# A change to a kernel

A Trainium2 kernel in Tile. Each change is traced through the code before it is run; then its result is given, and at the end why.

## The inputs

From the reference program:

~~~python
D_MODEL = 2048
BATCH = 1
SEQ = 512
DEPTH = 1
N_META = 16
MIX_WIDTH = D_MODEL
SSM_WIDTH = MIX_WIDTH // 2
ATTN_WIDTH = MIX_WIDTH - SSM_WIDTH
SSM_GROUP_CH = 16
SSM_GROUPS = SSM_WIDTH // SSM_GROUP_CH
SSM_STATE = 64
ATTN_HEAD_DIM = 64
ATTN_HEADS = ATTN_WIDTH // ATTN_HEAD_DIM
Q_BLOCK = 128
D_FF = (11 * D_MODEL) // 4
CONV_W = 3
IN_PROJ = SSM_WIDTH + 3 * ATTN_WIDTH
RMS_EPS = 1e-6
DT_MIN = 1e-3
DT_MAX = 1e-1
kernel_name = "hymba_s5_stickbreak_convffn"
_first_inputs = setup_inputs
_narrow_inputs = setup_inputs
~~~

The reference program's inputs, by name, type and shape:

~~~text
x: float32 [1, 512, 2048]
meta_tokens: float32 [16, 2048]
norm_mix_g: float32 [1, 2048]
w_in: float32 [1, 2048, 4096]
ssm_lambda_re: float32 [1, 64, 64]
ssm_lambda_im: float32 [1, 64, 64]
ssm_log_dt: float32 [1, 64]
ssm_b_re: float32 [1, 64, 64, 16]
ssm_b_im: float32 [1, 64, 64, 16]
ssm_c_re: float32 [1, 64, 16, 64]
ssm_c_im: float32 [1, 64, 16, 64]
ssm_d: float32 [1, 64, 16]
w_glu: float32 [1, 1024, 1024]
b_glu: float32 [1, 1024]
g_ssm_out: float32 [1, 1024]
g_attn_out: float32 [1, 1024]
w_out: float32 [1, 2048, 2048]
norm_ffn_g: float32 [1, 2048]
w_up: float32 [1, 2048, 11264]
conv_w: float32 [1, 3, 11264]
conv_b: float32 [1, 11264]
w_down: float32 [1, 5632, 2048]
norm_final_g: float32 [2048]
~~~

## The kernel

This version passes the check below. Parts that the changes do not touch are left out, as marked.

~~~python
import math
from contextlib import ExitStack
import numpy as np
import concourse.bass as bass
import concourse.tile as tile
from concourse import mybir
from concourse._compat import with_exitstack
F32 = mybir.dt.float32
F32R = mybir.dt.float32r
BF16 = mybir.dt.bfloat16
I32 = mybir.dt.int32
U32 = mybir.dt.uint32
AF = mybir.ActivationFunctionType
ALU = mybir.AluOpType
PSUM = bass.MemoryType.PSUM
DRAM = bass.MemoryType.DRAM
P = 128
D = 2048
NM = 16
SEQ = 512
L = NM + SEQ
T0 = 14
LT = L - T0
KT = D // P
DFF = 5632
NF = DFF // P
EPS = 1e-6
NC4 = L // 4
NEG = -1.0e30
PERIOD = 1600.0
PERATT = 950.0
SLACK = 3
PERX = 1100.0
HOLD = True
MIR = 60
LAGS = (2, 4, 6)
V_GMIX, V_GSSM, V_GATT, V_GFFN, V_GFIN, V_BGLU, V_CB = 0, 16, 24, 32, 48, 64, 72
V_CW = V_CB + 2 * NF
V_N = V_CW + 6 * NF
ORD = [o for p in range(8) for o in (p, p + 8)]
PROD = ("11", "s1", "s2", "s4", "s3", "12", "22")
NEEDS = {"11": ("11",), "s1": ("s1",), "s2": (), "s4": ("12",), "s3": ("s3",), "12": ("12",), "22": ("22",)}
BLOCKS = {"11": ("11",), "12": ("12",), "22": ("22",), "s1": ("21", "22"), "s3": ("21", "11")}
SUMS = {"s2": ("s1", "11"), "s4": ("s2", "12")}
READS = {x: [n for n in SUMS if x in SUMS[n]] + ["split"] for x in PROD}
ND = 6
def build(tc, io, nslots=67, manual=True):
    nc = tc.nc
    ctx = ExitStack()
    with ctx:
        if manual:
            ctx.enter_context(tc.manual_schedule())
        cst = ctx.enter_context(tc.tile_pool(name="cst", bufs=1))
        wp = ctx.enter_context(tc.tile_pool(name="wp", bufs=3))
        sl = ctx.enter_context(tc.tile_pool(name="sl", bufs=nslots))
        psd = ctx.enter_context(tc.tile_pool(name="psd", bufs=3, space=PSUM))
        psz = ctx.enter_context(tc.tile_pool(name="psz", bufs=3, space=PSUM))
        psy = ctx.enter_context(tc.tile_pool(name="psy", bufs=2, space=PSUM))
        dram = ctx.enter_context(tc.tile_pool(name="dram", bufs=1, space=DRAM))
        phase = [None, None]
        def open_phase(name):
            if phase[0] is not None:
                phase[1].__exit__(None, None, None)
            phase[0] = None
            if name:
                phase[1] = tc.tile_pool(name=name, bufs=2)
                phase[0] = phase[1].__enter__()
        def small(shape, tag, dt=F32, bufs=1):
            uid[0] += 1
            return phase[0].tile(list(shape), dt, tag=tag, bufs=bufs, name=f"{tag}_{uid[0]}")
        V, S, G, PE = nc.vector, nc.scalar, nc.gpsimd, nc.tensor
        uid = [0]
        def slot(shape, dt=F32):
            uid[0] += 1
            return sl.tile(list(shape), dt, tag="s", name=f"s{uid[0]}")
        table = [None]
        def act(out, in_, func, **kw):
            if func in (AF.Exp, AF.Ln):
                if table[0] != "explog":
                    S.preload_act_table_set("natural_log_exp_and_others")
                table[0] = "explog"
            elif func not in (AF.Abs, AF.Square, AF.Copy, AF.Identity):
                table[0] = func
            S.activation(out, in_, func, **kw)
        def tt(e, out, a, b, op):
            e.tensor_tensor(out, a, b, op=op)
        def mul(e, out, a, b):
            e.tensor_tensor(out, a, b, op=ALU.mult)
        def add(e, out, a, b):
            e.tensor_tensor(out, a, b, op=ALU.add)
        def sub(e, out, a, b):
            e.tensor_tensor(out, a, b, op=ALU.subtract)
        vec = cst.tile([P, V_N], F32, name="vec")
        def vcol(off, j):
            return vec[:, off + j : off + j + 1]
        consts = cst.tile([P, 2, P], F32, name="consts")
        ident = consts[:, 0, :]
        ones = consts[:, 1, :]
        identb = cst.tile([P, P], BF16, name="identb")
        mask0 = cst.tile([P, P], BF16, name="mask0")
        mask = cst.tile([P, P], BF16, name="mask")
        mask5 = cst.tile([64, 16], F32, name="mask5")
        steady = cst.tile([P, L], F32, name="steady")
        epsc = cst.tile([P, 1], F32, name="epsc")
        def make_consts():
            G.memset(steady, 1.0)
            S.copy(identb, ident)
            for m, base in ((mask0, 12), (mask, 0)):
                t = slot([P, P])
                G.memset(t, 0.0)
                f = slot([P, P])
                G.affine_select(f, t, pattern=[[-1, P]], compare_op=ALU.is_ge, fill=NEG, base=base, channel_multiplier=1)
                S.copy(m, f)
            nc.sync.dma_start(mask5, io["mask5"])
# ... lines 115 to 135 left out
        def fetch(i):
            if not i < len(plan) or i in done or i in wraw:
                return
            if isinstance(plan[i], tuple):
                f, n = plan[i]
                g = group.setdefault(f, {})
                for blk in NEEDS[n]:
                    if blk in g:
                        continue
                    if blk[0] == "1":
                        g[blk] = wp.tile([P, 8, P], F32, tag="raw", name=f"wu{f}_{blk}")
                    elif blk == "s1":
                        g[blk] = phase[0].tile([P, 8, P], F32, tag="S", bufs=3, name=f"wu{f}_{blk}")
                    else:
                        g[blk] = phase[0].tile([P, 8, P], F32, tag="raw2", bufs=2, name=f"wu{f}_{blk}")
                    for r, k in enumerate(BLOCKS[blk]):
                        x = 8 * (int(k[1]) - 1)
                        src = io["w_up"][f if k[0] == "1" else NF + f][:, x : x + 8, :]
                        if r == 0:
                            nc.sync.dma_start(g[blk], src)
                        else:
                            nc.gpsimd.dma_start(g[blk], src, accum_op=ALU.add)
                return
            n = plan[i].shape[1]
            raw = wp.tile([P, 8, P], F32, tag="raw", name=f"wr{i}")
            for r in [slice(0, 3), slice(3, 8)] if i == 0 else [slice(0, n)]:
                nc.sync.dma_start(raw[:, r], plan[i][:, r])
            wraw[i] = raw
        def prep(i):
# ... lines 165 to 171 left out
            def total(a, b):
                uid[0] += 1
                t = phase[0].tile([P, 8, P], F32, tag="S", bufs=3, name=f"S{uid[0]}")
                add(V, t, a, b)
                return t
# ... lines 177 to 181 left out
        def used(f, x, by):
            left = group[f].setdefault("left", {k: set(v) for k, v in READS.items()})
            left[x].discard(by)
            if not left[x]:
                del group[f][x], left[x]
            if not left:
                del group[f]
        whi_of = {}
        def split_hi(i):
            if not i < len(plan) or i in done or i in whi_of:
                return
            prep(i)
            raw = ssum[i] if i in ssum else wraw[i]
            n = 8 if i in ssum else plan[i].shape[1]
            hi = wp.tile([P, 8, P], F32R, tag="whi", name=f"wh{i}")
            for r in [slice(0, 3), slice(3, 8)] if i == 0 else [slice(0, n)]:
                S.copy(hi[:, r], raw[:, r])
            whi_of[i] = hi
        def split_lo(i):
# ... lines 201 to 212 left out
            lo = wp.tile([P, 8, P], F32R, tag="wlo", name=f"wl{i}")
# ... lines 214 to 216 left out
        def split_w(i):
            if i < len(plan) and i not in done and i not in wsp:
                if i in resident:
                    fetch(i)
                    raw = wraw.pop(i)
                    done.add(i)
                    parts = ([], [])
                    for x in range(2):
                        hi, lo = slot([P, 4, P], F32R), slot([P, 4, P], F32R)
                        S.copy(hi, raw[:, 4 * x : 4 * x + 4, :])
                        sub(V, lo, raw[:, 4 * x : 4 * x + 4, :], hi.bitcast(F32))
                        for y in range(4):
                            parts[0].append(hi[:, y, :])
                            parts[1].append(lo[:, y, :])
                    wsp[i] = parts
                    return
                split_lo(i)
        def next_w():
            i = pos[0]
            pos[0] += 1
            split_w(i)
            split_w(i + 1)
            return wsp.pop(i)
        def ahead():
            split_w(pos[0] + 1)
            fetch(pos[0] + 2)
            fetch(pos[0] + 3)
        lanes = []
        credit = [0.0]
        period = [PERIOD]
        hold = [False]
        def step():
            for g in list(lanes[0]):
                if next(g, "end") == "end":
                    lanes[0].remove(g)
            if not lanes[0]:
                lanes.pop(0)
        def pulse(ns):
            if hold[0]:
                return
            credit[0] += ns
            while credit[0] >= period[0]:
                credit[0] -= period[0]
                if lanes:
                    step()
        def drain():
            while lanes:
                step()
        def mm3(ps, whi, wlo, xhi, xlo, start, stop, **kw):
            PE.matmul(ps, whi, xhi, start=start, stop=False, **kw)
            PE.matmul(ps, whi, xlo, start=False, stop=False, **kw)
            PE.matmul(ps, wlo, xhi, start=False, stop=stop, **kw)
        def bank(shape, pool=psd, tag="d"):
            uid[0] += 1
            return pool.tile(list(shape), F32, tag=tag, name=f"{tag}{uid[0]}")
        turn = [2]
        def dbank(shape):
            turn[0] += 1
            return bank(shape, psy, "y") if len(lanes) == 2 and turn[0] % 5 > 2 else bank(shape)
        def dense(kts, halves, evac, mid=None, cut=lambda x, a, b: x[:, a:b]):
            n = len(kts)
            widths = [int(np.prod(cut(kts[0][0], a, b).shape[1:])) for a, b in halves]
            pss = [dbank([P, x]) for x in widths]
            for k in range(0, n, 8):
                w = next_w()
                for i, (a, b) in enumerate(halves):
                    for j in range(8):
                        xh, xl = kts[k + j]
                        mm3(pss[i], w[0][:, j, :], w[1][:, j, :], cut(xh, a, b), cut(xl, a, b), k + j == 0, k + j == n - 1)
                        if j < 7:
                            pulse(1.4 * widths[i])
                    if i == 0:
                        ahead()
                    if mid:
                        mid(k, i)
                    if k + 8 >= n:
                        evac(pss[i], a, b)
        def rms(*args, **kw):
            for _ in rms_steps(*args, **kw):
                pass
        def rms_steps(out, acc, parts, width, pool=(psy, "y"), last=()):
            n = range(len(parts))
            lo = parts[0][0]
            v, y, t = [[x[:, a - lo : b - lo] for a, b in parts] for x in [slot([P, 528]) for _ in range(3)]]
            for i, (a, b) in enumerate(parts):
                ps = bank([P, b - a], *pool)
                PE.matmul(ps, ones, acc[:, a:b], start=True, stop=not last)
                for x in last:
                    PE.matmul(ps, ones, x, start=False, stop=x is last[-1])
                act(t[i], ps, AF.Ln, bias=epsc, scale=1.0 / width)
                V.tensor_scalar(v[i], ps, 1.0 / width, EPS, op0=ALU.mult, op1=ALU.add)
                ps = None
# ... lines 309 to 316 left out
            yield
            for i, (a, b) in enumerate(parts):
                V.scalar_tensor_tensor(out[:, a:b], t[i], 1.5, y[i], op0=ALU.add, op1=ALU.mult)
        def rstd_tile():
            uid[0] += 1
            return cst.tile([P, 528], F32, tag="rstd", bufs=2, name=f"rstd{uid[0]}")
        def acc_square(acc, first, x, n):
            if first:
                act(acc[:, :n], x, AF.Square)
            else:
                q = slot([P, 528])
                act(q[:, :n], x, AF.Square)
                add(G, acc[:, :n], acc[:, :n], q[:, :n])
        def split_high(x, g, n):
            hi, lo = slot([P, n], F32R), slot([P, n], F32R)
            S.mul(hi, x, g)
            return (hi, lo), (lo, x, g, hi)
        def split_low(lo, x, g, hi):
            V.scalar_tensor_tensor(lo, x, g, hi.bitcast(F32), op0=ALU.mult, op1=ALU.subtract)
        def split(x, g=None, n=528):
            hi = slot([P, n], F32R)
            lo = slot([P, n], F32R)
            if g is None:
                S.copy(hi, x)
                sub(V, lo, x, hi.bitcast(F32))
            else:
                S.mul(hi, x, g)
                V.scalar_tensor_tensor(lo, x, g, hi.bitcast(F32), op0=ALU.mult, op1=ALU.subtract)
            return hi, lo
        def ssm_params(sp):
            e = V
            prm = small([P, 3, 32], "prm")
            nc.scalar.dma_start(prm, io["prm"])
            bb = slot([P, 32, 16])
# ... lines 351 to 357 left out
            def new():
                return small([P, 32], "p", bufs=24)
            def ts(a, s1, o1, s2=None, o2=None):
                r = new()
                if o2 is None:
                    e.tensor_scalar(r, a, s1, None, op0=o1)
                else:
                    e.tensor_scalar(r, a, s1, s2, op0=o1, op1=o2)
                return r
            def t2(a, b, op):
                r = new()
                e.tensor_tensor(r, a, b, op=op)
                return r
            def stt(a, s, b, o1, o2):
                r = new()
                e.scalar_tensor_tensor(r, a, s, b, op0=o1, op1=o2)
                return r
            MAGIC = 12582912.0
            def rint(a, scale):
                r = ts(a, scale, ALU.mult, MAGIC, ALU.add)
                return ts(r, MAGIC, ALU.subtract)
# ... lines 379 to 392 left out
            M, A, SU = ALU.mult, ALU.add, ALU.subtract
# ... lines 394 to 439 left out
            AK = small([P, 2, 5, 32], "AK")
# ... lines 441 to 461 left out
            def cmul_small(o, a, b):
                t1 = small([P, 2, 32], "c1", bufs=2)
                t2_ = small([P, 2, 32], "c2", bufs=2)
                mul(e, t1, a[:, 0:1, :].to_broadcast([P, 2, 32]), b)
                mul(e, t2_, a[:, 1:2, :].to_broadcast([P, 2, 32]), b)
                sub(e, o[:, 0, :], t1[:, 0, :], t2_[:, 1, :])
                add(e, o[:, 1, :], t1[:, 1, :], t2_[:, 0, :])
# ... lines 469 to 473 left out
            def newc():
                return small([P, 2, 32], "cw", bufs=11)
            def csq(a):
                o = newc()
                cmul_small(o, a, a)
                return o
# ... lines 480 to 531 left out
            AR = small([P, 2, 4, 32], "AR")
# ... lines 533 to 541 left out
            PB = [slot([P, 4, P]) for _ in range(2)]
            HB = [slot([P, 4, P]) for _ in range(4)]
            BB = [slot([P, 4, P]) for _ in range(2)]
            TB = slot([P, 4, P])
# ... lines 546 to 549 left out
        udram = dram.tile([8, 4, 32, 4, NC4], F32, name="udram")
        ydram = dram.tile([8, 4, 32, 4, NC4], F32, name="ydram")
        uready = [0]
        SP, BT = {}, {}
        def ssm_lane():
            open_phase("ssm")
            yield from ssm_params(SP)
            yield from ssm_prep(0, SP)
            for _ in range(SLACK):
                yield
            for j in range(8):
                while uready[0] <= j:
                    yield
                yield from ssm_main(j, SP, ssm_prep(j + 1, SP) if j < 7 else iter(()))
            open_phase(None)
        halves = [slice(0, 64), slice(64, 128)]
        loaded = {}
        def chunks_in(j):
            if j not in loaded:
                loaded[j] = slot([P, 4, NC4])
                nc.sync.dma_start(loaded[j], udram[j].rearrange("s x q c -> (s x) q c"))
            return loaded[j]
        def ssm_prep(j, sp):
# ... lines 573 to 576 left out
            E = [slot([P, 4, NC4]) for _ in range(2)]
            def outer(t, ax):
                return t[:, :, qs].rearrange("p n q -> p q n").unsqueeze(ax).to_broadcast([P, 4, 6, 12])
            def v4(t):
                return t.rearrange("p q (a b) -> p q a b", b=12)
            def rotation(c):
                ta, tb = slot([P, 4, 72]), slot([P, 4, 72])
                mul(V, v4(ta), outer(P1[0], 3), outer(P0[c], 2))
                mul(V, v4(tb), outer(P1[1], 3), outer(P0[1 - c], 2))
                tt(V, E[c][:, :, MIR:], ta, tb, ALU.subtract if c == 0 else ALU.add)
            def mirror(c):
                act(E[c][:, :, MIR - 1 :: -1], E[c][:, :, MIR + 1 : 2 * MIR + 1], AF.Copy, scale=1.0 - 2.0 * c)
            full = [P, 4, 4, 16]
            def blk(t):
                return [
                    t[64 * x : 64 * x + 64].rearrange("p q (s i h) -> p s q i h", s=4, i=2)[:, :, :, x, :] for x in range(2)
                ]
            def cplx(c, a, b):
                t = [small([P, 256], "x", bufs=8).rearrange("p (s q h) -> p s q h", q=4, h=16) for i in range(2)]
                mul(V, t[0], a[0], b[c])
                mul(V, t[1], a[1], b[1 - c])
                tt(V, t[0], t[0], t[1], ALU.subtract if c == 0 else ALU.add)
                return t[0]
            def place(t, out):
                for hf, r in enumerate(halves):
                    S.copy(blk(out)[hf], t[r])
            def place_b(c):
                for x, r in enumerate(halves):
                    b = sp["bbar"][c][r, qs, :]
                    act(blk(BB[c])[x], b.unsqueeze(1).to_broadcast([64, 4, 4, 16]), AF.Copy, scale=1.0 - 2.0 * c)
            PB, HB, BB = sp["PB"], sp["HB"][j % 2], sp["BB"]
# ... lines 608 to 634 left out
        def ssm_main(j, sp, ahead):
# ... lines 636 to 638 left out
            PB, BB, TB = sp["PB"], sp["BB"], sp["TB"]
            U = chunks_in(j)
            GT = []
# ... lines 642 to 689 left out
            W = [slot([P, 4, NC4]) for _ in range(2)]
# ... lines 691 to 723 left out
            Y = slot([P, 4, NC4])
            for x in range(2):
                ps = bank([P, 2, NC4], psz, "z")
                for q in range(2):
                    qq = 2 * x + q
                    PE.matmul(ps[:, q, :], TB[:, qq, :], U[:, qq, :], start=q == 0, stop=False, skip_group_check=True)
                    PE.matmul(ps[:, q, :], HB[0][:, qq, :], St[0][:, qq, :], start=False, stop=False, skip_group_check=True)
                    PE.matmul(ps[:, q, :], HB[1][:, qq, :], St[1][:, qq, :], start=False, stop=q == 1, skip_group_check=True)
                act(Y[:, 2 * x : 2 * x + 2, :], ps, AF.Gelu_apprx_tanh)
            nc.sync.dma_start(ydram[j].rearrange("t x q c -> (t x) q c"), Y)
            yield
        qkv = dram.tile([3, 8, P, L], F32, name="qkv")
        QT, KTS, VT = 0, 1, 2
        qkv_ready = [0]
        yatt = [None] * 8
        ydone = dram.tile([8, P, LT], F32, name="ydone")
        def at_tile(n, m):
            return small([P, 528], "at", bufs=6)[:n, :m]
        class Unit:
            def __init__(self, u):
                self.u = u
                self.ks, self.qs, self.vts = [], [], []
                self.st, self.yps = {}, {}
            def load(self, what):
                return_ = []
                for p in range(2):
                    t = slot([P, L])
                    a = 12 if what == QT else 0
                    nc.sync.dma_start(t[:, a:], qkv[what, 2 * self.u + p, :, a:])
                    return_.append(t)
                return return_
            def loads(self):
                self.kf, self.qf, self.vf = self.load(KTS), self.load(QT), self.load(VT)
            def prep(self):
                kf, qf, vf = self.kf, self.qf, self.vf
                self.vf = None
                for t in kf:
                    self.ks.append(split(t))
                yield
                for p in range(2):
                    dct = {}
                    for nm, base, n in (("A", 13, 244), ("B", 257, 256), ("T", 512, 16)):
                        if nm == "T":
                            hl = [small([P, 4, 16], "qt", F32R, bufs=8) for x in range(2)]
                            for x in hl:
                                G.memset(x.bitcast(U32), 0)
                            h0 = 2 * p
                        else:
                            hl = [slot([P, 2, n], F32R) for _ in range(2)]
                            for x in hl:
                                G.memset(x[0:64, 1, :].bitcast(U32), 0)
                                G.memset(x[64:128, 0, :].bitcast(U32), 0)
                            h0 = 0
                        for i in range(2):
                            r = slice(64 * i, 64 * i + 64)
                            S.copy(hl[0][r, h0 + i, :], qf[p][r, base : base + n])
                            sub(V, hl[1][r, h0 + i, :], qf[p][r, base : base + n], hl[0][r, h0 + i, :].bitcast(F32))
                        dct[nm] = (hl[0], hl[1], base)
                    self.qs.append(dct)
                    yield
                for v in vf:
                    vt = slot([P, 4, P])
                    vt4 = small([16, P], "vt4", bufs=4)
                    ps = bank([P, 4, P], psz, "z")
                    for t in range(4):
                        PE.transpose(ps[:, t, :], v[:, P * t : P * t + P], ident)
                    S.copy(vt, ps)
                    ps = bank([16, P], psz, "z")
                    PE.transpose(ps, v[:, 512:528], ident)
                    S.copy(vt4, ps)
                    self.vts.append((vt, vt4))
                    yield
                for p in range(2):
                    yatt[2 * self.u + p] = slot([P, LT])
            chunks = [("A", 13, 116), ("A", 129, 128), ("B", 257, 128), ("B", 385, 128)]
            items = [(0, (0, 1, 2, 3)), (1, (0, 1)), (1, (2, 3))] + [(j, (x,)) for j in (2, 3) for x in range(4)] + [None]
            def stage_a(self, it):
                if it is None:
                    n, m = 64, L
                    z = slot([P, L])[:64]
                    for x in range(2):
                        b = bank([64, 264], psz, "z")
                        for p in range(2):
                            (kh, kl), (qh, ql, _) = self.ks[p], self.qs[p]["T"]
                            for i_, (kk, qq) in enumerate(((kh, qh), (kl, qh), (kh, ql))):
                                PE.matmul(
                                    b, qq.rearrange("p h q -> p (h q)"), kk[:, 264 * x : 264 * x + 264],
                                    start=p == 0 and i_ == 0, stop=p == 1 and i_ == 2,
                                )
                        if x == 0:
                            S.copy(z[:, :264], b)
                        else:
                            S.copy(z[:, 264:512], b[:, :248])
                            add(V, z[:, 512:], b[:, 248:], mask5)
                    z = [z]
                else:
                    j, hs = it
                    name, a, n = self.chunks[j]
                    k = P * (j + 1)
                    m = len(hs) * k
                    nb, lead = (2, mask0) if j == 0 else (1, mask)
                    nh = len(hs) // nb
                    zs = [bank([P, nh, k], psz, "z")[:n] for _ in range(nb)]
                    for b in zs:
                        PE.matmul(
                            b[:, :, k - P :], identb[:, :n], lead.unsqueeze(1).to_broadcast([P, nh, P]),
                            start=True, stop=False, skip_group_check=True,
                        )
                    for x, hd in enumerate(hs):
                        p, i = hd // 2, hd % 2
                        if j == 0:
                            r = slice(64 * i, 64 * i + 64)
                            PE.matmul(
                                zs[i][:, p, :], self.qf[p][r, a : a + n], self.kf[p][r, :k],
                                start=False, stop=p == 1, skip_group_check=True,
                            )
                            continue
                        (kh, kl), (qh, ql, base) = self.ks[p], self.qs[p][name]
                        r = slice(a - base, a - base + n)
                        for i_, (qq, kk) in enumerate(((qh, kh), (qh, kl), (ql, kh))):
                            PE.matmul(
                                zs[0][:, x, :], qq[:, i, r], kk[:, :k],
                                start=False, stop=x == nh - 1 and i_ == 2, skip_group_check=True,
                            )
                    if j == 0:
                        self.kf = self.qf = None
                    z = [b.rearrange("p h k -> p (h k)") for b in zs]
                t = at_tile(n, m)
                w = m // len(z)
                for x, b in enumerate(z):
                    act(t[:, w * x : w * x + w], b, AF.Abs)
                act(t, t, AF.Exp, scale=-1.0)
                act(t, t, AF.Ln, bias=1.0)
                self.st[it] = z, t, n, m
            def stage_a2(self, it):
                z, t, n, m = self.st[it]
                c = at_tile(n, m)
                w = m // len(z)
                for x, b in enumerate(z):
                    r = slice(w * x, w * x + w)
                    V.scalar_tensor_tensor(t[:, r], b, 0.0, t[:, r], op0=ALU.max, op1=ALU.add)
                w = m if it is None else m // len(it[1])
                for x in range(0, m, w):
                    V.tensor_tensor_scan(
                        c[:, x : x + w][:, ::-1], steady[:n, :w], t[:, x : x + w][:, ::-1], 0.0, op0=ALU.mult, op1=ALU.add
                    )
                w = m // len(z)
                for x, b in enumerate(z):
                    r = slice(w * x, w * x + w)
                    sub(V, c[:, r], b, c[:, r])
                self.st[it] = c
            def stage_b(self, it):
                c = self.st[it]
                if it is None:
                    b = bank([P, 5, 64], psz, "z")
                    w = at_tile(P, 320).rearrange("p (t q) -> p t q", t=5)
                    for t in range(5):
                        k = min(P, L - P * t)
                        PE.transpose(b[:k, t, :], c[:, P * t : P * t + k], ident[:64, :64])
                    act(w[:, :4], b[:, :4], AF.Exp)
                    act(w[:16, 4], b[:16, 4], AF.Exp)
                    self.st[it] = w.rearrange("p t (h q) -> p t h q", h=4)
                    return
                j, hs = it
                n = self.chunks[j][2]
                nb = len(hs) * (j + 1)
                b = bank([P, nb, n], psz, "z")
                for x in range(nb):
                    PE.transpose(b[:, x, :], c[:, P * x : P * x + P], ident[:n, :n])
                w = slot([P, nb, n])
                act(w, b, AF.Exp)
                self.st[it] = w
            def stage_c(self, it):
                y = yatt[2 * self.u : 2 * self.u + 2]
                if it is None:
                    w = self.st.pop(it)
                    yp = bank([P, 2, 16], psy, "y")
                    for t in range(5):
                        m = P if t < 4 else L - 4 * P
                        for p in range(2):
                            vv = self.vts[p][0][:, t, :] if t < 4 else self.vts[p][1]
                            for i in range(2):
                                PE.matmul(
                                    yp[64 * i : 64 * i + 64, p, :], vv[:m, 64 * i : 64 * i + 64], w[:m, t, 2 * p + i, :],
                                    start=t == 0 and p == 0, stop=t == 4, skip_group_check=True,
                                )
                    for p in range(2):
                        V.tensor_copy(y[p][:, 512 - T0 :], yp[:, p, :])
                    return
                j, hs = it
                _, a, n = self.chunks[j]
                if hs[-1] % 2 == 0:
                    return
                ws = {}
                for x in self.items[:-1]:
                    if x in self.st and x[0] == j and x[1][-1] <= hs[-1]:
                        w = self.st.pop(x)
                        for g, hd in enumerate((0, 2, 1, 3) if j == 0 else x[1]):
                            ws[hd] = w[:, (j + 1) * g : (j + 1) * (g + 1), :]
                if hs[0] < 2:
                    self.yps[j] = bank([P, 2, n], psy, "y")
                yp = self.yps[j]
                for p in sorted({hd // 2 for hd in ws}):
                    for t in range(j + 1):
                        for i in range(2):
                            PE.matmul(
                                yp[64 * i : 64 * i + 64, p, :], self.vts[p][0][:, t, 64 * i : 64 * i + 64], ws[2 * p + i][:, t, :],
                                start=t == 0 and p == 0, stop=t == j, skip_group_check=True,
                            )
                if hs[-1] == 3:
                    e = max(T0 - a, 0)
                    for p in range(2):
                        V.tensor_copy(y[p][:, a + e - T0 : a - T0 + n], yp[:, p, e:])
                    del self.yps[j]
            def stage_d(self, it):
                for j in (2 * self.u, 2 * self.u + 1):
                    if j == 0:
                        acc_a.append(slot([P, 528]))
                    acc_square(acc_a[0], j == 0, yatt[j], LT)
                    if self.u < 3:
                        nc.sync.dma_start(ydone[j], yatt[j])
                        yatt[j] = None
        acc_a, ya = [], [None] * 8
        HT = [(0, 258), (258, 514)]
        def att_lane():
            open_phase("att")
            period[0] = PERATT
            todo = {}
            now = [0]
            A2, B, C = LAGS
            def tick(n):
                for _ in range(n):
                    for f, it in todo.pop(now[0], []):
                        f(it)
                    now[0] += 1
                    yield
# ... lines 960 to 984 left out
            rs = rstd_tile()
            yield from rms_steps(rs, acc_a.pop(), HT, 1024)
            last = None
            for j in (6, 7, 0, 1, 2, 3, 4, 5):
# ... lines 989 to 994 left out
            open_phase("ffn")
        lanes.append([ssm_lane()])
        lanes.append([att_lane()])
        HF = [(0, 264), (264, 528)]
        HQ = [(12, 270), (270, 528)]
        accx = slot([P, 528])
        xg, xraw = [], []
        def load_x(k):
            x = slot([P, L])
            nc.sync.dma_start(x, io["xT"][k])
            xraw.append(x)
        def split_x(k):
            xg.append(split(xraw[k], vcol(V_GMIX, k), L))
        def square_x(k):
            if k == 0:
                act(accx[:, :L], xraw[k], AF.Square)
            else:
                q = slot([P, 528])
                act(q[:, :L], xraw[k], AF.Square)
                add(V, accx[:, :L], accx[:, :L], q[:, :L])
            xraw[k] = None
        G.memset(epsc, EPS)
        act(cst.tile([P, 1], F32, name="warm"), epsc, AF.Square)
        load_x(0)
        nc.sync.dma_start(vec, io["vec"])
        fetch(0)
        load_x(1)
        load_x(2)
        fetch(1)
        load_x(3)
        load_x(4)
        fetch(2)
        for k in range(5, KT):
            load_x(k)
        nc.sync.dma_start(consts, io["consts"])
        split_x(0)
        split_w(0)
        split_x(1)
        banks = [bank([P, 264], *pl) for pl in [(psd, "d")] * 3 + [(psz, "z")] * 3]
        us = [slot([P, 4, NC4]) for _ in range(3)]
        w = None
        rstd = rstd_tile()
        for k in range(KT):
            for j in range(3):
                i = 3 * k + j
                if i % 8 == 0:
                    w = next_w()
                for x, (a, b) in enumerate(HF):
                    xh, xl = xg[k]
                    mm3(banks[2 * j + x], w[0][:, i % 8, :], w[1][:, i % 8, :], xh[:, a:b], xl[:, a:b], k == 0, k == KT - 1)
                if i % 8 == 4:
                    ahead()
                if j < 2 and len(xg) < min(KT, 2 * k + 4):
                    split_x(len(xg))
                if j and 6 <= k < 14:
                    square_x(2 * (k - 6) + j - 1)
            if k == 8:
# ... lines 1052 to 1057 left out
        def evac_u(j, u, ps, a, b):
            uv = u.rearrange("p s c -> p c s")[:, a // 4 : b // 4, :]
            mul(V, uv, ps.rearrange("p (c s) -> p c s", s=4), rstd[:, a:b].rearrange("p (c s) -> p c s", s=4))
            if b == L:
                nc.sync.dma_start(udram[j].rearrange("s x q c -> (x q) s c"), u)
                uready[0] = j + 1
        for j in range(3):
            for x, (a, b) in enumerate(HF):
                evac_u(j, us[j], banks[2 * j + x], a, b)
        us = banks = None
# ... lines 1068 to 1071 left out
        def ready_y(k, i):
            if k == 0 and i == 0:
                for j in range(8):
                    y = slot([P, 4, NC4])
# ... lines 1076 to 1079 left out
            else:
                for j in range(4 * i, 4 * i + 4):
                    hi, lo = slot([P, 4, NC4], F32R), slot([P, 4, NC4], F32R)
                    S.copy(hi, yraw[j])
                    sub(V, lo, yraw[j], hi.bitcast(F32))
                    ys.append((hi, lo))
# ... lines 1086 to 1091 left out
                    def evac(ps, a, b):
                        if what == QT:
                            V.scalar_tensor_tensor(t[:, a:b], ps, 0.125, rstd[:, a:b], op0=ALU.mult, op1=ALU.mult)
                        else:
                            mul(V, t[:, a:b], ps, rstd[:, a:b])
# ... lines 1097 to 1101 left out
        HG = [(0, 2), (2, 4)]
# ... lines 1103 to 1111 left out
            def gate(ps, a, b):
                act(sg[:, a:b, :], ps.rearrange("p (t c) -> p t c", t=2), AF.Sigmoid, bias=vcol(V_BGLU, j))
                mul(V, yy[:, 8:].rearrange("p (c t) -> p t c", t=4)[:, a:b, :], yr[:, a:b, 2:], sg[:, a:b, :])
# ... lines 1115 to 1125 left out
        def ssm_done(o, t):
            x = slot([P, LT])
            nc.sync.dma_start(x, io["xT"][o][:, T0:])
            add(G, t, t, x)
            h.append(t)
# ... lines 1131 to 1133 left out
            def evac(ps, a, b):
                if o < 2:
                    S.copy(t[:, a:b], ps)
                else:
                    mul(V, t[:, a:b], ps, rs[:, a:b])
# ... lines 1139 to 1150 left out
        HX = 258
        hres = dram.tile([KT, P, LT], F32, name="hres")
        X = {n: [None] * 8 for n in PROD}
        xg, T1 = {}, {}
        def x_scaled(o):
            nc.gpsimd.dma_start(hres[o], h[o])
            xg[o] = slot([P, LT])
            S.mul(xg[o], h[o], vcol(V_GFFN, o))
            h[o] = None
# ... lines 1160 to 1176 left out
        def x_hi(p, n):
            x, t = x_sum(p, n), slot([P, 2, HX], F32R)
            S.copy(t[:, 0, :], x)
            X[n][p] = (t[:, 0, :], t[:, 1, :])
            return x, t
        def x_lo(x, t):
            sub(V, t[:, 1, :], x, t[:, 0, :].bitcast(F32))
        EARLY = 5
# ... lines 1185 to 1199 left out
        ncw = cst.tile([P, 3 * NF], F32, name="ncw")
# ... lines 1201 to 1212 left out
        fact = dram.tile([NF, P, SEQ], F32, name="fact")
        queue = []
        def conv(src, w, bias):
            c = slot([P, SEQ])
            yield lambda: act(c, src[:, 2:514], AF.Identity, bias=bias, scale=w[2])
            yield lambda: V.scalar_tensor_tensor(c, src[:, 1:513], w[1], c, op0=ALU.mult, op1=ALU.add)
            yield lambda: V.scalar_tensor_tensor(c, src[:, 0:512], w[0], c, op0=ALU.mult, op1=ALU.add)
            return c
        def gated(f, rg, rv):
            yield lambda: mul(V, rg, rg, rstd_f[:, :LT])
            g = yield from conv(rg, [vcol(V_CW, 3 * f + x) for x in range(3)], vcol(V_CB, f))
            yield lambda: mul(V, rv[:, HX:], rv[:, HX:], rstd_f[:, HX:LT])
            s = slot([P, SEQ])
            yield lambda: act(s, g, AF.Silu)
            v = yield from conv(rv, [ncw[:, 3 * f + x : 3 * f + x + 1] for x in range(3)], vcol(V_CB, NF + f))
            yield lambda: mul(V, s, s, v)
            yield lambda: nc.gpsimd.dma_start(fact[f], s)
        def later(n):
            while n and queue:
                x = next(queue[0], None)
                if x is None:
                    queue.pop(0)
                else:
                    x()
                    n -= 1
        def copy(ps, n):
            t = slot([P, HX])[:, :n]
            S.copy(t, ps)
            return t
        fs, fraw = {}, {}
        h[:] = [None] * KT
        def load_f(f):
            if f < NF:
                fraw[f] = slot([P, SEQ])
                nc.sync.dma_start(fraw[f], fact[f])
        def split_f(f):
            if f < NF:
                fs[f] = split(fraw.pop(f), None, SEQ)
        def load_h(o):
            if o < KT:
                h[o] = slot([P, LT])
                nc.sync.dma_start(h[o], hres[o])
# ... lines 1255 to 1321 left out
        def preload():
            S.preload_act_table_set("natural_log_exp_and_others")
            table[0] = "explog"
# ... lines 1325 to 1366 left out
        def finals(e, x, r, a):
            ot = slot([P, 2, 256])
            for i in range(2):
                mul(e, ot[:, i, :], h[2 * x + i][:, a + 2 : a + 258], r)
            rows = slice(2 * x * P, 2 * x * P + 2 * P)
            nc.sync.dma_start(io["out"][rows, a : a + 256].rearrange("(i p) t -> p i t", i=2), ot)
        def finish():
            yield from rms_steps(rz, accz, [(0, 256)], D)
            for x in range(8):
                finals(V, x, rz[:, :256], 0)
                yield
# ... lines 1378 to 1402 left out
        for _ in fin:
# ... lines 1404 to 1413 left out
def layout(x, meta_tokens, norm_mix_g, w_in, ssm_lambda_re, ssm_lambda_im, ssm_log_dt, ssm_b_re, ssm_b_im,
# ... lines 1415 to 1420 left out
    def blocks(w, cols=None, rows=None):
        if cols is not None:
            w = w[:, cols]
        if rows is not None:
            w = w[rows]
        k, n = w.shape
        return ac(w.reshape(k // P, P, n // P, P).transpose(2, 1, 0, 3))
# ... lines 1428 to 1441 left out
    def put(off, v):
        vec[:, off : off + v.size // P] = v.reshape(-1, P).T
# ... lines 1444 to 1452 left out
    def st(v):
        return v.reshape((32, 2) + v.shape[1:]).transpose((1, 2, 0) + tuple(range(3, v.ndim + 1))).reshape((P, 32) + v.shape[2:])
# ... lines 1455 to 1462 left out
    kk = np.arange(16)
    a["mask5"] = np.tile(np.where(kk[None] < kk[:, None], 0.0, NEG), (4, 1)).astype(f)
    a["consts"] = ac(np.stack([np.eye(P, dtype=f), np.ones((P, P), f)], 1))
    return {k: v.astype(f, copy=False) for k, v in a.items()}
def kernel(**inputs):
    import concourse.bacc as bacc
    from concourse.bass_utils import run_bass_kernel_spmd
    arrays = layout(**{k: np.asarray(v) for k, v in inputs.items()})
    nc = bacc.Bacc("TRN2", target_bir_lowering=False, num_devices=1)
    io = {k: nc.dram_tensor(k, v.shape, F32, kind="ExternalInput").ap() for k, v in arrays.items()}
    io["out"] = nc.dram_tensor("out", (D, SEQ), F32, kind="ExternalOutput").ap()
    with tile.TileContext(nc) as tc:
        build(tc, io)
    r = run_bass_kernel_spmd(nc, [arrays], core_ids=[0])
    return np.ascontiguousarray(r.results[0]["out"].T)[None]
~~~

## The check

Each version is built for the chip and then run in the instruction-level simulator with its race detector on. The run must end, and the outputs must be finite and agree with the reference within bounds. A version can fail by a data race, a semaphore race, a deadlock, NaN or inf, wrong values, a read of memory that it has not written, or a refusal by the build. The simulator fills memory that was never written with NaN and refuses most reads of bytes that still belong to an earlier tile. Tile gives a tile its slot at its first write; tiles of one tag take their slots in the order in which the code first writes them, while other ready work may be reordered; a deadlock over slots is found when the kernel is built.

## Change 1, to the kernel above

~~~diff
--- before.py
+++ after.py
@@ -28,7 +28,7 @@
 NC4 = L // 4
 NEG = -1.0e30
 PERIOD = 1600.0
-PERATT = 950.0
+PERATT = 900.0
 SLACK = 3
 PERX = 1100.0
 HOLD = True
@@ -54,8 +54,8 @@
         wp = ctx.enter_context(tc.tile_pool(name="wp", bufs=3))
         sl = ctx.enter_context(tc.tile_pool(name="sl", bufs=nslots))
         psd = ctx.enter_context(tc.tile_pool(name="psd", bufs=3, space=PSUM))
-        psz = ctx.enter_context(tc.tile_pool(name="psz", bufs=3, space=PSUM))
-        psy = ctx.enter_context(tc.tile_pool(name="psy", bufs=2, space=PSUM))
+        psz = ctx.enter_context(tc.tile_pool(name="psz", bufs=4, space=PSUM))
+        psy = ctx.enter_context(tc.tile_pool(name="psy", bufs=1, space=PSUM))
         dram = ctx.enter_context(tc.tile_pool(name="dram", bufs=1, space=DRAM))
         phase = [None, None]
         def open_phase(name):
@@ -269,10 +269,12 @@
         def bank(shape, pool=psd, tag="d"):
             uid[0] += 1
             return pool.tile(list(shape), F32, tag=tag, name=f"{tag}{uid[0]}")
-        turn = [2]
+        turn = [0]
         def dbank(shape):
             turn[0] += 1
-            return bank(shape, psy, "y") if len(lanes) == 2 and turn[0] % 5 > 2 else bank(shape)
+            if len(lanes) != 2 or (turn[0] > 2 and turn[0] % 4 != 2):
+                return bank(shape)
+            return bank(shape, psz, "z") if turn[0] == 2 else bank(shape, psy, "y")
         def dense(kts, halves, evac, mid=None, cut=lambda x, a, b: x[:, a:b]):
             n = len(kts)
             widths = [int(np.prod(cut(kts[0][0], a, b).shape[1:])) for a, b in halves]
@@ -299,7 +301,7 @@
             lo = parts[0][0]
             v, y, t = [[x[:, a - lo : b - lo] for a, b in parts] for x in [slot([P, 528]) for _ in range(3)]]
             for i, (a, b) in enumerate(parts):
-                ps = bank([P, b - a], *pool)
+                ps = bank([P, b - a], *(pool if i == 0 or pool[0] is psd else (psz, "z")))
                 PE.matmul(ps, ones, acc[:, a:b], start=True, stop=not last)
                 for x in last:
                     PE.matmul(ps, ones, x, start=False, stop=x is last[-1])
@@ -762,23 +764,18 @@
                 yield
                 for p in range(2):
                     dct = {}
-                    for nm, base, n in (("A", 13, 244), ("B", 257, 256), ("T", 512, 16)):
-                        if nm == "T":
-                            hl = [small([P, 4, 16], "qt", F32R, bufs=8) for x in range(2)]
-                            for x in hl:
-                                G.memset(x.bitcast(U32), 0)
-                            h0 = 2 * p
-                        else:
-                            hl = [slot([P, 2, n], F32R) for _ in range(2)]
-                            for x in hl:
-                                G.memset(x[0:64, 1, :].bitcast(U32), 0)
-                                G.memset(x[64:128, 0, :].bitcast(U32), 0)
-                            h0 = 0
-                        for i in range(2):
-                            r = slice(64 * i, 64 * i + 64)
-                            S.copy(hl[0][r, h0 + i, :], qf[p][r, base : base + n])
-                            sub(V, hl[1][r, h0 + i, :], qf[p][r, base : base + n], hl[0][r, h0 + i, :].bitcast(F32))
-                        dct[nm] = (hl[0], hl[1], base)
+                    hi, lo = slot([P, 500], F32R), slot([P, 500], F32R)
+                    S.copy(hi, qf[p][:, 13:513])
+                    sub(V, lo, qf[p][:, 13:513], hi.bitcast(F32))
+                    dct["Q"] = (hi, lo)
+                    hl = [small([P, 4, 16], "qt", F32R, bufs=8) for x in range(2)]
+                    for x in hl:
+                        G.memset(x.bitcast(U32), 0)
+                    for i in range(2):
+                        r = slice(64 * i, 64 * i + 64)
+                        S.copy(hl[0][r, 2 * p + i, :], qf[p][r, 512:528])
+                        sub(V, hl[1][r, 2 * p + i, :], qf[p][r, 512:528], hl[0][r, 2 * p + i, :].bitcast(F32))
+                    dct["T"] = hl
                     self.qs.append(dct)
                     yield
                 for v in vf:
@@ -795,7 +792,7 @@
                     yield
                 for p in range(2):
                     yatt[2 * self.u + p] = slot([P, LT])
-            chunks = [("A", 13, 116), ("A", 129, 128), ("B", 257, 128), ("B", 385, 128)]
+            chunks = [(13, 116), (129, 128), (257, 128), (385, 128)]
             items = [(0, (0, 1, 2, 3)), (1, (0, 1)), (1, (2, 3))] + [(j, (x,)) for j in (2, 3) for x in range(4)] + [None]
             def stage_a(self, it):
                 if it is None:
@@ -804,7 +801,7 @@
                     for x in range(2):
                         b = bank([64, 264], psz, "z")
                         for p in range(2):
-                            (kh, kl), (qh, ql, _) = self.ks[p], self.qs[p]["T"]
+                            (kh, kl), (qh, ql) = self.ks[p], self.qs[p]["T"]
                             for i_, (kk, qq) in enumerate(((kh, qh), (kl, qh), (kh, ql))):
                                 PE.matmul(
                                     b, qq.rearrange("p h q -> p (h q)"), kk[:, 264 * x : 264 * x + 264],
@@ -818,33 +815,32 @@
                     z = [z]
                 else:
                     j, hs = it
-                    name, a, n = self.chunks[j]
+                    a, n = self.chunks[j]
                     k = P * (j + 1)
                     m = len(hs) * k
-                    nb, lead = (2, mask0) if j == 0 else (1, mask)
-                    nh = len(hs) // nb
-                    zs = [bank([P, nh, k], psz, "z")[:n] for _ in range(nb)]
-                    for b in zs:
-                        PE.matmul(
-                            b[:, :, k - P :], identb[:, :n], lead.unsqueeze(1).to_broadcast([P, nh, P]),
-                            start=True, stop=False, skip_group_check=True,
-                        )
-                    for x, hd in enumerate(hs):
-                        p, i = hd // 2, hd % 2
-                        if j == 0:
-                            r = slice(64 * i, 64 * i + 64)
+                    if hs[0] % 2 == 0:
+                        lead, nh = (mask0, 2) if j == 0 else (mask, 1)
+                        zs = [bank([P, nh, k], psz, "z")[:n] for _ in range(2)]
+                        for b in zs:
                             PE.matmul(
-                                zs[i][:, p, :], self.qf[p][r, a : a + n], self.kf[p][r, :k],
-                                start=False, stop=p == 1, skip_group_check=True,
+                                b[:, :, k - P :], identb[:, :n], lead.unsqueeze(1).to_broadcast([P, nh, P]),
+                                start=True, stop=False, skip_group_check=True,
                             )
-                            continue
-                        (kh, kl), (qh, ql, base) = self.ks[p], self.qs[p][name]
-                        r = slice(a - base, a - base + n)
-                        for i_, (qq, kk) in enumerate(((qh, kh), (qh, kl), (ql, kh))):
-                            PE.matmul(
-                                zs[0][:, x, :], qq[:, i, r], kk[:, :k],
-                                start=False, stop=x == nh - 1 and i_ == 2, skip_group_check=True,
-                            )
+                        for p in (0, 1) if j == 0 else (hs[0] // 2,):
+                            (kh, kl), (qh, ql) = self.ks[p], self.qs[p]["Q"]
+                            for i_, (qq, kk, o) in enumerate(
+                                ((self.qf[p], self.kf[p], a),) if j == 0 else ((qh, kh, a - 13), (qh, kl, a - 13), (ql, kh, a - 13))
+                            ):
+                                for i in range(2):
+                                    r = slice(64 * i, 64 * i + 64)
+                                    PE.matmul(
+                                        zs[i][:, p if j == 0 else 0, :], qq[r, o : o + n], kk[r, :k],
+                                        start=False, stop=p == 1 if j == 0 else i_ == 2, skip_group_check=True,
+                                    )
+                        if j > 1:
+                            self.second = zs.pop()
+                    else:
+                        zs = [self.second]
                     if j == 0:
                         self.kf = self.qf = None
                     z = [b.rearrange("p h k -> p (h k)") for b in zs]
@@ -885,7 +881,7 @@
                     self.st[it] = w.rearrange("p t (h q) -> p t h q", h=4)
                     return
                 j, hs = it
-                n = self.chunks[j][2]
+                n = self.chunks[j][1]
                 nb = len(hs) * (j + 1)
                 b = bank([P, nb, n], psz, "z")
                 for x in range(nb):
@@ -911,7 +907,7 @@
                         V.tensor_copy(y[p][:, 512 - T0 :], yp[:, p, :])
                     return
                 j, hs = it
-                _, a, n = self.chunks[j]
+                a, n = self.chunks[j]
                 if hs[-1] % 2 == 0:
                     return
                 ws = {}
@@ -1026,6 +1022,8 @@
         fetch(2)
         for k in range(5, KT):
             load_x(k)
+            if k == 10:
+                fetch(3)
         nc.sync.dma_start(consts, io["consts"])
         split_x(0)
         split_w(0)
~~~

### Trace

1. The diff in order.
 - `PERATT` goes from 950 to 900, a pacing number.
 - `psz` goes from 3 to 4 buffers and `psy` from 2 to 1.
 - `dbank` starts its turn at 0 and picks among tags "y", "z" and "d" by a new rule.
 - `rms_steps` takes its second part from `psz`, unless the pool is `psd`.
 - `Unit.prep` drops the zero-padded A/B tiles for `hi, lo` of [P, 500] under "Q"; "T" becomes a pair.
 - `chunks` loses its name field.
 - `stage_a` uses two z banks per even item, and for j > 1 keeps one in `self.second`.
 - `stage_b` and `stage_c` follow the new chunk tuples.
 - The load loop gains `fetch(3)` at k == 10 (tag "raw", 3 buffers).

2. PSUM capacity. 3 + 4 + 1 = 8 tiles, each at most one bank. The largest shapes, such as [P, 1, 512] and [P, 4, 128] in fp32, are 2 KiB. Eight banks exist, so the space holds exactly.

3. `dbank` trips with two lanes.
 - Turn 1 gives y and turn 2 gives z; turns 3, 4, 5 give d and turn 6 gives y; 7, 8, 9 give d and 10 gives y.
 - `dense` takes two at a time: (y, z), (d, d), (d, y), (d, d), (d, y). No call asks for two y banks, so one `psy` buffer serves.
 - Can dense's y meet attention's held `yps[j]`? `step` advances only `lanes[0]`, and `lanes.append([ssm_lane()])` comes before `att_lane`. While both are listed, the SSM lane runs; once it is popped the length is 1 and `dbank` returns d.
 - Whether `x_lane` is appended during attention is in lines left out.

4. z during the first projection. `banks` holds 3 d and 3 z from k = 0 to the evacuation. The rstd call itself is in the omitted lines after `if k == 8`. Any two-part `rms_steps` there with the default pool takes y for part 0 and z for part 1. Three z are held and the fourth is free, so it does not wait on `banks`. The first dense's z comes after `us = banks = None`. It leaves three z for the SSM lane, the old pool size.

5. `psy` inside attention.
 - j = 2: head 0 returns, head 1 opens `self.yps[2]`, head 2 returns, head 3 finishes and deletes it. j = 3 opens after that.
 - j = 1: (0, 1) opens and (2, 3) closes. j = 0 opens and closes in one item.
 - `None` takes `yp` last, so one y is live at a time within a unit.
 - The two-part rms after the units uses y then z, with no yps open.

6. z inside attention.
 - Items 0, 1 and 2 take two banks each until `stage_a2` reads them for the last time in `sub(V, c[:, r], b, c[:, r])`.
 - For j = 2, head 0 takes two, head 1 takes none, head 2 takes two, head 3 none.
 - Does `self.second` pin a bank? At head 2 the attribute still names head 1's bank until `self.second = zs.pop()`. Counted pessimistically that is 1 old + 2 new = 3, plus one transpose bank from `stage_b` or `prep`, which makes 4.
 - If a tick runs the older items' stages first, the item 1 to item 2 hand-over peaks at 2 + 1 (`stage_b`), then 2 are freed and 2 taken.
 - If `stage_a` ran first, 2 + 2 + 1 would exceed four. The tick order is in the `att_lane` lines left out, so this remains a risk and not a finding.

7. New matmul operands.
 - `o = a - 13` gives 116, 244 and 372, with n = 128; 372 + 128 = 500 is the tile's edge. `hi` covers qf columns 13..512, which `load` wrote from column 12 on. Chunk 0 reads qf 13..128 directly.
 - `qq[r, ...]` and `kk[r, :k]` both start at partition 0 or 64, legal row positions, with K = 64. Without zero padding, each head's sum runs only over its own 64 rows, which is the same sum as before.
 - The Trainium skill's PSUM page warns that writes from different row tiles into one bank collide. Here row half i always writes `zs[i]`, a separate tile and so a separate bank. The mask matmul before it uses all 128 rows, so it shares its row groups with either half; it is no partner in the row-tile concurrency.

8. Accumulation flags. The mask matmul has `start=True` on each bank, which clears the whole bank's bits over the written quadrants. The first matmul with `start=False` in a bank overwrites columns 0..k-P, the later ones add there, and all add onto the last 128. Each bank has one opener and one stream: for j = 1, 3 matmuls at k = 256; for j = 3, 3 at k = 512; for j = 0, two at `p` = 0 and 1. `stop` falls on `i_ == 2`, or on p == 1 for j = 0. Nothing else clears the bank.

9. Head order. For j = 0 bank i holds heads i and i + 2, so the order is 0, 2, 1, 3, which `stage_c` expects. For j = 1 the banks are heads hs[0] and hs[0] + 1, matching `x[1]`; m = 512, and w = 256 per bank and per scan. For j > 1 the popped bank is the odd head's, consumed by the next item with the same k and n, since `items` lists x in 0..3 order. `self.second` is therefore written before it is read in each unit.

10. "T". `dct["T"] = hl` is unpacked as `(qh, ql)`. The zero memset covers the tile first, then rows r at index 2p + i are written, as before. `chunks[j][1]` is n and `a, n = self.chunks[j]` agrees. The named "A"/"B" lookups in the printed code are gone.

11. `fetch(3)`.
 - Fetches 0, 1 and 2 fill the three raw buffers, so the fourth waits for raw 0. Can that close a cycle?
 - Raw 0's readers are `split_w(0)`'s copy and subtraction (`split_lo` partly left out). On ScalarE and VectorE they follow `split_x(0)`, which needs x 0 and `vec`, all requested before `fetch(3)`.
 - Loads 11 to 15 and `consts` may queue behind the wait, but nothing printed before `split_w(0)` reads them. Raw 0 frees and the queue moves. `i in wraw` makes the later `fetch(3)` a no-op.

12. Weighing. No certain fault was found. The main remaining risk is a slot cycle on z or y, set by the hidden tick order in `att_lane`; a builder objection to float32r at 64 rows comes next. The riskiest new access is the bank carried in `self.second`, closed by the even item writing it and `zs = [self.second]` reading it in the very next item. The forecast is that the version builds and agrees with the reference.

Verdict before the run: it passes the check (chance of passing: 75 in 100).

### Result

The version deadlocked.

~~~text
DeadlockException: Deadlock detected!
Tile wr3_123 (needed by I-124, InstDMACopy from kernel.py::162) is waiting for a slot of tag 'raw' of pool 'wp' (bufs=3); all of that tag's slots are held by wr0_96, wr1_103, wr2_109.
If the tiles on a line above must be live at the same time, raise bufs= for their tag or give some of them another tag.
  line 1472, in kernel: with tile.TileContext(nc) as tc:
~~~

## Trying a fix

The message says that `wr3`, the DMA write in `fetch(3)`, wants a fourth `raw` tile while `wr0`, `wr1` and `wr2` hold all 3 buffers. Step 11 of the trace saw that wait but missed the order of tag "s". The added `fetch(3)` at `k == 10` stands on the sync queue before the loads of x 11 to 15. `load_x` takes these from `slot`, tag "s". The `hi` and `lo` of `split_x(0)` carry that tag too and are written later in the code, so they wait for those five first writes. ScalarE reaches the copy in `split_w(0)` only after the one in `split_x(0)`, so `wr0` is never freed: a cycle. The request has to follow the five loads and the reads that free `wr0`. Directly after `split_w(0)` it meets both, still ahead of the projection loop; a fourth buffer would cost SBUF.

~~~diff
--- before.py
+++ after.py
@@ -1023,9 +1023,8 @@
         for k in range(5, KT):
             load_x(k)
-            if k == 10:
-                fetch(3)
         nc.sync.dma_start(consts, io["consts"])
         split_x(0)
         split_w(0)
+        fetch(3)
         split_x(1)
         banks = [bank([P, 264], *pl) for pl in [(psd, "d")] * 3 + [(psz, "z")] * 3]
~~~

All sixteen x loads and `consts` now precede the waiting DMA, so `split_x(0)` gets its slots and `split_w(0)` can free `wr0`, likely dropped in the left-out part of `split_lo`. No tile or buffer is added. A later `fetch(3)` remains a no-op. The remaining risk is a second deadlock on tag "z" in attention, where `self.second` keeps a bank and the tick order is not printed; the count of four appears to suffice. Chance of passing: 77 in 100.

The patched version passed the check.

The run confirms that the moved `fetch(3)` builds and that the rest of the change, the z and y banks included, agrees with the reference; the patched version was not run on a chip. The patch cures the fault for the check and gives up only the place ahead of x 11 to 15 and `consts`. "The copy in `split_x(0)`" is `S.mul(hi, x, g)`. "Has to follow" both is too strong: by the try's account, following the loads alone would do. The message names only the wait on tag "raw"; the link through tag "s" is read from the code, and the patch moves the request behind the loads and behind `split_w(0)` at once, so the run does not test that link alone. That `wr0` is dropped in `split_lo` rests on left-out lines; the pass shows only that its slot is freed.

## Why change 1 failed

The rule comes from the check's text: tiles of one tag are first written in code order, and other ready work may be reordered only if it is ready. That x 11 to 15 stay behind the waiting DMA rests on the order of the sync queue; the build enters `tc.manual_schedule()`, whose own code is not printed. A tile that waits for a slot must therefore hold back nothing that its slot's readers need. Before the change, in the printed lines, `ahead()` first called `fetch(3)`, after `split_w(0)`, after the `split_w(1)` inside `next_w()` and after every x load.

On a chip. The build stops while the instructions are being ordered, so no program exists and nothing reaches a chip.

The trace in hindsight. Step 11 went wrong. It found the right place, noted that "the fourth waits for raw 0", and closed with "Raw 0 frees and the queue moves." It asked whether anything before `split_w(0)` uses data from the later loads, and not whether `split_x(0)`, ahead of the readers of raw 0, needs slots of a tag whose earlier first writes stand behind the wait.

Two printed facts pointed to it: `load_x` and `split` both call `slot`, which has one tag, "s", and the check's text fixes the order of first writes within a tag. The remark that loads 11 to 15 "may queue behind the wait" thus held the missing link.

Step 12 ranked the z and y slot cycle first and the float32r doubt next, and its forecast that the version builds was false. Neither is a fault that the check met: the patched version keeps those lines and passes.

To carry over. When a prefetch is moved earlier, count the tiles of its tag written before it. If they already fill `bufs`, list what is written behind it on its queue, and check that the readers which must free a slot, and what stands ahead of them on their engines, need none of it: neither its data nor its place in the order of first writes of a shared tag. Writing the prefetch after those readers is the plain remedy.
